# A change to a kernel

A Trainium2 kernel in Tile. Each change is traced through the code before it is run; then its result is given, and at the end why.

## The inputs

From the reference program:

~~~python
D_MODEL = 2048
BATCH = 1
SEQ = 256
DEPTH = 1
MLSTM_HEADS = 8
MLSTM_QK_DIM = 128
MLSTM_V_DIM = 256
MLSTM_QK_WIDTH = MLSTM_HEADS * MLSTM_QK_DIM
MLSTM_V_WIDTH = MLSTM_HEADS * MLSTM_V_DIM
CHUNK = 64
CONV_WIDTH = D_MODEL
CONV_GROUPS = 16
CONV_K = 3
EPS = 1e-6
SPLIT_WIDTHS = (
    MLSTM_QK_WIDTH, MLSTM_QK_WIDTH,
    MLSTM_V_WIDTH, MLSTM_V_WIDTH, MLSTM_V_WIDTH,
    MLSTM_HEADS, MLSTM_HEADS,
    CONV_WIDTH, CONV_WIDTH, CONV_WIDTH, CONV_WIDTH,
    D_MODEL, D_MODEL,
)
IN_WIDTH = sum(SPLIT_WIDTHS)
kernel_name = "hybrid_mlstm_shortconv_gated_block"
_drawn_inputs = setup_inputs
def setup_inputs(seed: int = 0) -> dict:
    key = jax.random.key(seed)
    ks = jax.random.split(key, 16)
    d = D_MODEL
    nrm = jax.random.normal
    x = nrm(ks[0], (BATCH, SEQ, d), jnp.float32)
    c = nrm(ks[1], (BATCH, d), jnp.float32)
    norm1_w = 1.0 + 0.05 * nrm(ks[2], (DEPTH, d), jnp.float32)
    w_ada = 0.3 * d ** -0.5 * nrm(ks[3], (DEPTH, d, 3 * d), jnp.float32)
    b_ada = 0.02 * nrm(ks[4], (DEPTH, 3 * d), jnp.float32)
    w_in = d ** -0.5 * nrm(ks[5], (DEPTH, d, IN_WIDTH), jnp.float32)
    b_in = 0.02 * nrm(ks[6], (DEPTH, IN_WIDTH), jnp.float32)
    offs = _split_offsets()
    f_off = offs[6]
    b_in = b_in.at[:, f_off:f_off + MLSTM_HEADS].add(jnp.linspace(3.0, 6.0, MLSTM_HEADS, dtype=jnp.float32))
    conv_w = CONV_K ** -0.5 * nrm(ks[7], (DEPTH, CONV_K, CONV_WIDTH), jnp.float32)
    headnorm_w = 1.0 + 0.05 * nrm(ks[8], (DEPTH, MLSTM_V_WIDTH), jnp.float32)
    w_proj_a = MLSTM_V_WIDTH ** -0.5 * nrm(ks[9], (DEPTH, MLSTM_V_WIDTH, d), jnp.float32)
    w_proj_b = CONV_WIDTH ** -0.5 * nrm(ks[10], (DEPTH, CONV_WIDTH, d), jnp.float32)
    w_out = d ** -0.5 * nrm(ks[11], (DEPTH, d, d), jnp.float32)
    normf_w = 1.0 + 0.05 * nrm(ks[12], (d,), jnp.float32)
    return {"x": x, "c": c, "norm1_w": norm1_w, "w_ada": w_ada, "b_ada": b_ada,
            "w_in": w_in, "b_in": b_in, "conv_w": conv_w, "headnorm_w": headnorm_w,
            "w_proj_a": w_proj_a, "w_proj_b": w_proj_b, "w_out": w_out, "normf_w": normf_w}
def setup_inputs(seed=0):
    import zlib
    import numpy as np
    out = dict(_drawn_inputs(seed))
    spreads = {}
    factors = {'norm1_w': 5.51, 'b_ada': 4.959, 'headnorm_w': 200.0}
    for name, (base, spread) in spreads.items():
        noise = np.random.default_rng([zlib.crc32(name.encode()), seed]).standard_normal(out[name].shape)
        drawn = base * np.exp(spread * noise) if base else spread * noise
        out[name] = __import__('jax').numpy.asarray(drawn.astype(out[name].dtype))
    for name, factor in factors.items():
        out[name] = (out[name] * factor).astype(out[name].dtype)
    return out
~~~

## The kernel

This version passes the check below.

~~~python
from collections import deque
from contextlib import ExitStack
import concourse.bass as bass
import concourse.tile as tile
from concourse import mybir
from concourse._compat import with_exitstack
F32 = mybir.dt.float32
F32R = mybir.dt.float32r
AF = mybir.ActivationFunctionType
ALU = mybir.AluOpType
PSUM = bass.MemoryType.PSUM
S, D, NH, DK, DV = 256, 2048, 8, 128, 256
EPS = 1e-6
OFF = {"qk": 0, "v": 2048, "o": 4096, "z": 6144, "if": 8192, "u": 8208, "B": 10256, "C": 12304,
       "zb": 14352, "gA": 16400, "gB": 18448}
COLS = ["n1", "b_shift", "b_scale", "b_gate", "qk", "gA", "gB", "u", "B", "C", "zb", "cw0", "cw1", "cw2"]
COL = {n: 16 * i for i, n in enumerate(COLS)}
NCOL = 16 * len(COLS) + 1
ROWS = ["c", "v", "o", "z", "hn", "nf"]
SEGMENTS = [("qk", 0, 2), ("v", 0, 4), ("o", 0, 6), ("z", 0, 9), ("gA", 0, 16),
            ("qk", 2, 16), ("v", 4, 16), ("o", 6, 16), ("z", 9, 16)]
FEATURE = ("qk", "gA")
KEEP = 4
def units():
    for grp, k0, k1 in SEGMENTS:
        for k in range(k0, k1):
            for half in range(2):
                yield ("outer", grp, k, half)
    for i in range(2):
        yield ("if", "if", i, 0)
    for j in range(4):
        for i in range(8):
            yield ("inner", "gB", j, i)
    for j in range(4):
        for grp in ("u", "C", "B", "zb"):
            for i in range(8):
                yield ("inner", grp, j, i)
    for j in range(4):
        for grp in ("yA", "yB"):
            for i in range(8):
                yield ("inner", grp, j, i)
    for k in range(16):
        for half in range(2):
            yield ("out", "out", k, half)
UNITS = list(units())
@with_exitstack
def body(ctx: ExitStack, tc: tile.TileContext, wu, wa, xT_d, x_d, cols_d, rows_d, out_d):
    nc = tc.nc
    act, dve, pool, pe, sync = nc.scalar, nc.vector, nc.gpsimd, nc.tensor, nc.sync
    slots = ctx.enter_context(tc.tile_pool(name="slots", bufs=1))
    wp = ctx.enter_context(tc.tile_pool(name="wp", bufs=1))
    ps = ctx.enter_context(tc.tile_pool(name="ps", bufs=2, space=PSUM))
    ctx.enter_context(tc.manual_schedule())
    RAW, AB, HL, HD = 6, 4, 3, 2
    def slot(tag, shape, name, dt=F32):
        return slots.tile(shape, dt, name=name, tag=tag)
    def psum(tag, name):
        return ps.tile([128, 2, 512], F32, name=name, tag=tag)
    def bcast_row(name, lo=0, n=D):
        return bass.AP(tensor=rows_d.tensor, offset=rows_d.offset + ROWS.index(name) * D + lo, ap=[[0, 128], [1, n]])
    cols = slot("cols", [128, NCOL], "cols")
    ident = slot("ident", [128, 128], "ident")
    ones = slot("ones", [128, 128], "ones")
    eps_c = slot("eps", [128, 1], "eps_c")
    dummy = slot("dummy", [128, 1], "dummy")
    def col(name, i, n=1):
        return cols[:, COL[name] + i:COL[name] + i + n]
    c_b = slot("cb", [128, D], "c_b")
    xT = slot("s2", [128, 16, S], "xT")
    sync.dma_start(c_b, bcast_row("c"))
    sync.dma_start(cols, cols_d)
    for i in range(4):
        sync.dma_start(xT[:, 4 * i:4 * i + 4, :], xT_d[:, 4 * i:4 * i + 4, :])
    dve.memset(ones, 1.0)
    dve.memset(eps_c, EPS)
    dve.memset(dummy, 1.0)
    pool.affine_select(ident, ones, pattern=[[-1, 128]], compare_op=ALU.is_equal, fill=0.0, base=0,
                       channel_multiplier=1)
    NU = len(UNITS)
    pieces = [(part, k, half) for k in range(16) for part in (1, 0) for half in range(2)]
    pieces += [(2, k, half) for k in range(16) for half in range(2)]
    stream = []
    nxt = 0
    due = 4.0
    for u in range(NU):
        while nxt < len(pieces) and nxt < due:
            stream.append(("a", nxt))
            nxt += 1
        stream.append(("w", u))
        due += 1.6 if u < 2 else 0.86
    raw, head, rest, ada = {}, {}, {}, {}
    state = {"issued": 0, "done": 0, "w": 0, "a": 0}
    def issue():
        while state["issued"] < len(stream):
            what, n = stream[state["issued"]]
            if what == "w":
                if n >= state["w"] + RAW:
                    return
                raw[n] = wp.tile([128, 1024], F32, name=f"raw{n}", tag="raw", bufs=RAW)
                sync.dma_start(raw[n], wu[n])
            else:
                if n >= state["a"] + AB:
                    return
                ada[n] = wp.tile([128, 1024], F32, name=f"ada{n}", tag="ada", bufs=AB)
                part, k, half = pieces[n]
                sync.dma_start(ada[n], wa[part, k, half])
            state["issued"] += 1
    issue()
    act.activation(c_b, c_b, AF.Silu)
    act.activation(dummy, dummy, AF.Sqrt)
    ssq = psum("g", "ssq")
    for k in range(16):
        sq = wp.tile([128, S], F32, name=f"sq{k}", tag="t1k", bufs=3)
        act.activation(sq, xT[:, k, :], AF.Square)
        pe.matmul(ssq[:, 0, :S], lhsT=ones, rhs=sq, start=(k == 0), stop=(k == 15))
    rstd_b = slot("rstd", [128, S], "rstd_b")
    act.activation(rstd_b, ssq[:, 0, :S], AF.Sqrt, bias=eps_c, scale=1.0 / D)
    dve.reciprocal(rstd_b, rstd_b)
    for k in range(16):
        pool.tensor_tensor(xT[:, k, :], xT[:, k, :], rstd_b, op=ALU.mult)
    bs1 = slot("bs1", [128, 16], "bs1")
    dve.tensor_scalar(bs1, cols[:, COL["b_scale"]:COL["b_scale"] + 16], 1.0, None, op0=ALU.add)
    hH = slot("s0", [128, 16, S], "hH", F32R)
    hL = slot("s1", [128, 16, S], "hL", F32R)
    acc = slot("acc", [128, 3, 16, 2], "acc")
    ab = slot("ab", [128, 2, 16], "ab")
    gate = slot("gate", [128, 16], "gate")
    def ada_piece(n):
        part, k, half = pieces[n]
        t = ada.pop(n)
        dve.scalar_tensor_tensor(t, t, 1.0, c_b[:, half * 1024:half * 1024 + 1024], op0=ALU.mult, op1=ALU.mult,
                                 accum_out=acc[:, part, k, half:half + 1])
        if part == 0 and half == 1:
            a, b = ab[:, 0, k:k + 1], ab[:, 1, k:k + 1]
            dve.scalar_tensor_tensor(a, acc[:, 1, k, 0:1], bs1[:, k:k + 1], acc[:, 1, k, 1:2], op0=ALU.add, op1=ALU.add)
            dve.tensor_tensor(a, a, col("n1", k), op=ALU.mult)
            dve.scalar_tensor_tensor(b, acc[:, 0, k, 0:1], col("b_shift", k), acc[:, 0, k, 1:2], op0=ALU.add, op1=ALU.add)
            act.activation(hH[:, k, :], xT[:, k, :], AF.Identity, bias=b, scale=a)
            hk = wp.tile([128, S], F32, name=f"h{k}", tag="t1k", bufs=3)
            act.activation(hk, xT[:, k, :], AF.Identity, bias=b, scale=a)
            dve.tensor_tensor(hL[:, k, :], hk, hH[:, k, :].bitcast(F32), op=ALU.subtract)
        if n == len(pieces) - 1:
            dve.tensor_tensor(gate, acc[:, 2, :, 0], acc[:, 2, :, 1], op=ALU.add)
            dve.tensor_tensor(gate, gate, cols[:, COL["b_gate"]:COL["b_gate"] + 16], op=ALU.add)
    keepH, keepL = {}, {}
    def split(n):
        kind, grp, k, half = UNITS[n]
        if kind == "out" and k >= 16 - KEEP:
            i = (k - (16 - KEEP)) * 2 + half
            h, l = keepH[i], keepL[i]
        else:
            h = wp.tile([128, 1024], F32R, name=f"wh{n}", tag="wh", bufs=HL)
            l = wp.tile([128, 1024], F32R, name=f"wl{n}", tag="wl", bufs=HL)
        r = raw.pop(n)
        act.activation(h, r, AF.Copy)
        dve.tensor_tensor(l, r, h.bitcast(F32), op=ALU.subtract)
        head[n], rest[n] = h, l
    def advance(upto):
        while state["done"] < len(stream):
            what, n = stream[state["done"]]
            if what == "w":
                if n > upto:
                    return
                split(n)
                state["w"] = n + 1
            else:
                ada_piece(n)
                state["a"] = n + 1
            state["done"] += 1
            issue()
    def mm_feature(tiles, w, j, sH, sL, k, first, last):
        wH, wL = w
        nb = 4 * len(tiles)
        for b in range(nb):
            o = tiles[b // 4].rearrange("p a (b n) -> p (a b) n", b=2)[:, b % 4, :]
            c = slice(j + 128 * b, j + 128 * b + 128)
            pe.matmul(o, lhsT=wH[:, c], rhs=sH[:, k, :], start=first and b % 2 == 0, stop=False, skip_group_check=True)
            pe.matmul(o, lhsT=wH[:, c], rhs=sL[:, k, :], start=False, stop=False, skip_group_check=True)
            pe.matmul(o, lhsT=wL[:, c], rhs=sH[:, k, :], start=False, stop=last and b % 2 == 1, skip_group_check=True)
    def mm_token(o, w, c0, aH, aL, k, t, first, last, banks=(0, 1)):
        wH, wL = w
        ts = slice(128 * t, 128 * t + 128)
        for a, ww, st, en in ((aH, wH, first, False), (aH, wL, False, False), (aL, wH, False, last)):
            for b in banks:
                pe.matmul(o[:, b, :], lhsT=a[:, k, ts], rhs=ww[:, c0 + 512 * b:c0 + 512 * b + 512], start=st, stop=en,
                          skip_group_check=True)
    fillers = deque()
    def run_fillers(n):
        for _ in range(min(n, len(fillers))):
            fillers.popleft()()
    dest = {}
    visits = {}
    def outer_begin(grp):
        if grp not in dest:
            tag = {"qk": "s3", "v": "s4", "o": "s5", "z": "s6", "gA": "s7"}[grp]
            if grp == "v":
                dest[grp] = slot(tag, [128, 2, NH, DV + 1], "v_ext")
                dve.memset(dest[grp][:, :, :, DV:DV + 1], 1.0)
            elif grp in FEATURE:
                dest[grp] = slot(tag, [128, 16, S], grp)
            else:
                dest[grp] = slot(tag, [128, 2, D], grp)
        visits[grp] = visits.get(grp, 0) + 1
    def outer_evac(grp, half, tiles):
        d = dest[grp]
        for i, p in enumerate(tiles):
            if grp in FEATURE:
                b0 = half * 8 + 4 * i
                pv = p.rearrange("p a (b n) -> p (a b) n", b=2)
                if visits[grp] == 1:
                    for b in range(4):
                        act.activation(d[:, b0 + b, :], pv[:, b, :], AF.Identity, bias=col(grp, b0 + b))
                else:
                    dve.tensor_tensor(d[:, b0:b0 + 4, :], pv, d[:, b0:b0 + 4, :], op=ALU.add)
            else:
                if grp == "v":
                    dd = d[:, i, 4 * half:4 * half + 4, :DV]
                    pv = p.rearrange("p a (b n) -> p (a b) n", b=2)
                else:
                    dd = d[:, i, half * 1024:half * 1024 + 1024]
                    pv = p.rearrange("p a n -> p (a n)")
                if visits[grp] == 1:
                    act.activation(dd, pv, AF.Copy)
                else:
                    dve.tensor_tensor(dd, pv, dd, op=ALU.add)
    def add_bias(grp):
        d = dest[grp]
        for half in range(2):
            bc = slot("bc", [128, 1024], f"bias_{grp}{half}")
            sync.dma_start(bc, bcast_row(grp, half * 1024, 1024))
            for i in range(2):
                if grp == "v":
                    dd = d[:, i, 4 * half:4 * half + 4, :DV]
                    bb = bc.rearrange("p (h n) -> p h n", h=4)
                else:
                    dd, bb = d[:, i, half * 1024:half * 1024 + 1024], bc
                pool.tensor_tensor(dd, dd, bb, op=ALU.add)
    def activate(d, func):
        def part(i):
            return lambda: act.activation(d[:, i], d[:, i], func)
        return [part(i) for i in range(d.shape[1])]
    def outer_after(grp, last_visit):
        if not last_visit:
            if grp not in FEATURE:
                add_bias(grp)
            return
        d = dest[grp]
        if grp == "o":
            dv = d.rearrange("p t (a n) -> p (t a) n", a=2)
            fillers.extend(activate(dv, AF.Sigmoid))
        elif grp == "gA":
            dv = d.rearrange("p (a b) n -> p a (b n)", b=4)
            fillers.extend(activate(dv, AF.Sigmoid))
        elif grp == "z":
            dv = d.rearrange("p t (a n) -> p (t a) n", a=2)
            fillers.extend(activate(dv, AF.Silu))
            def headnorm(half):
                def go():
                    bc = slot("bc", [128, 1024], f"hn{half}")
                    sync.dma_start(bc, bcast_row("hn", half * 1024, 1024))
                    for i in range(2):
                        dd = d[:, i, half * 1024:half * 1024 + 1024]
                        pool.tensor_tensor(dd, dd, bc, op=ALU.mult)
                return go
            fillers.extend([headnorm(0), headnorm(1)])
    ml = {}
    def gates_rows(pif):
        R = slot("cb", [NH, 8, S], "gate_rows")
        ml["R"] = R
        act.activation(R[:, 0, :], pif[0:NH, 0, :S], AF.Identity, bias=cols[0:NH, NCOL - 1:NCOL])
        act.activation(R[:, 1, :], pif[32:32 + NH, 0, :S], AF.Identity, bias=cols[32:32 + NH, NCOL - 1:NCOL])
    def gates_math():
        R = ml["R"]
        r = [R[:, i, :] for i in range(8)]
        def one():
            dve.tensor_scalar(r[2], r[1], -1.0, None, op0=ALU.mult)
            dve.tensor_tensor(r[3], r[1], r[2], op=ALU.max)
            act.activation(r[3], r[3], AF.Exp, scale=-1.0)
        def two():
            dve.tensor_scalar(r[4], r[3], 1.0, None, op0=ALU.add)
            act.activation(r[5], r[4], AF.Ln)
            dve.tensor_scalar(r[6], r[4], -1.0, None, op0=ALU.add)
            dve.tensor_tensor(r[6], r[3], r[6], op=ALU.subtract)
            dve.reciprocal(r[7], r[4])
        def three():
            dve.tensor_tensor(r[6], r[6], r[7], op=ALU.mult)
            dve.tensor_tensor(r[5], r[5], r[6], op=ALU.add)
            dve.scalar_tensor_tensor(r[1], r[1], 0.0, r[5], op0=ALU.min, op1=ALU.subtract)
            dve.memset(r[2], 0.0)
            dve.tensor_tensor_scan(r[3], r[1], r[2], 0.0, op0=ALU.add, op1=ALU.add)
        def four():
            dve.tensor_tensor(r[0], r[0], r[3], op=ALU.subtract)
            dve.tensor_tensor_scan(r[4], r[0], r[0], 0.0, op0=ALU.max, op1=ALU.max)
            dve.tensor_scalar(r[5], r[4], -1.0, None, op0=ALU.mult)
            dve.scalar_tensor_tensor(r[6], r[3], -1.0, r[4], op0=ALU.mult, op1=ALU.subtract)
        return [one, two, three, four]
    def gates_cols():
        R = ml["R"]
        pt = psum("a", "gates_t")
        for t in range(2):
            ts = slice(128 * t, 128 * t + 128)
            pe.transpose(pt[:, 0, t * 8:t * 8 + 8], R[:, 0, ts], ident[0:NH, 0:NH])
            pe.transpose(pt[:, 0, 16 + t * 8:24 + t * 8], R[:, 6, ts], ident[0:NH, 0:NH])
        gc = slot("gcols", [128, 2, 2, NH], "gcols")
        ml["a"], ml["enm"] = gc[:, 0], gc[:, 1]
        act.activation(gc[:, 0].rearrange("p t h -> p (t h)"), pt[:, 0, 0:16], AF.Copy)
        act.activation(gc[:, 1].rearrange("p t h -> p (t h)"), pt[:, 0, 16:32], AF.Exp)
        ml["ss"] = slot("ss", [128, 2, NH], "ss")
    def stage_a(h):
        qk = dest["qk"]
        p = psum("a", f"sc{h}")
        q, k = qk[:, h, :], qk[:, NH + h, :]
        pe.matmul(p[:, 0, 0:256], lhsT=k[:, 0:128], rhs=q, start=True, stop=False, skip_group_check=True)
        pe.matmul(p[:, 0, 256:384], lhsT=k[:, 128:256], rhs=q[:, 128:256], start=False, stop=True, skip_group_check=True)
        pe.matmul(p[:, 1, 0:256], lhsT=ident[0:NH, h:h + 1].to_broadcast([NH, 128]), rhs=ml["R"][:, 5, :],
                  start=True, stop=True)
        ml["p", h] = p
    def stage_b(h):
        p = ml.pop(("p", h))
        d = wp.tile([128, 3, 128], F32, name=f"d{h}", tag="dmat", bufs=3)
        df = d.rearrange("p a n -> p (a n)")
        for lo, hi, t in ((0, 256, 0), (256, 384, 1)):
            dve.tensor_scalar(df[:, lo:hi], p[:, 1, 128 * t:256], ml["a"][:, t, h:h + 1], 0.0, op0=ALU.add, op1=ALU.min)
        act.activation(df, df, AF.Exp)
        pool.affine_select(d[:, 0:3:2, :], d[:, 0:3:2, :], pattern=[[0, 2], [1, 128]], compare_op=ALU.is_ge,
                           fill=0.0, base=0, channel_multiplier=-1)
        dve.scalar_tensor_tensor(df, p[:, 0, 0:384], DK ** -0.5, df, op0=ALU.mult, op1=ALU.mult)
        ml["d", h] = d
    def stage_c(h):
        d = ml.pop(("d", h))
        v = dest["v"]
        p = psum("a", f"num{h}")
        n = DV + 1
        pe.matmul(p[:, 0, :n], lhsT=d[:, 0, :], rhs=v[:, 0, h, :], start=True, stop=True)
        pe.matmul(p[:, 1, :n], lhsT=d[:, 1, :], rhs=v[:, 0, h, :], start=True, stop=False)
        pe.matmul(p[:, 1, :n], lhsT=d[:, 2, :], rhs=v[:, 1, h, :], start=False, stop=True)
        ml["n", h] = p
    def stage_d(h):
        p = ml.pop(("n", h))
        o = dest["o"]
        dn = wp.tile([128, 2, 1], F32, name=f"dn{h}", tag="dn", bufs=2)
        den = p[:, :, DV:DV + 1]
        act.activation(dn, den, AF.Abs)
        dve.tensor_tensor(dn, dn, ml["enm"][:, :, h:h + 1], op=ALU.max)
        dve.reciprocal(dn, dn)
        for t in range(2):
            ov = o[:, t, h * DV:h * DV + DV]
            dve.scalar_tensor_tensor(ov, p[:, t, :DV], dn[:, t, :], ov, op0=ALU.mult, op1=ALU.mult)
            junk = wp.tile([128, S], F32, name=f"junk{h}{t}", tag="t1k", bufs=3)
            act.activation(junk, ov, AF.Square, accum_out=ml["ss"][:, t, h:h + 1])
    def stage_e():
        ss = ml["ss"]
        act.activation(ss, ss, AF.Sqrt, bias=eps_c, scale=1.0 / DV)
        dve.reciprocal(ss, ss)
    def stage_y(h):
        o, z, ss = dest["o"], dest["z"], ml["ss"]
        for t in range(2):
            c = slice(h * DV, h * DV + DV)
            dve.scalar_tensor_tensor(o[:, t, c], o[:, t, c], ss[:, t, h:h + 1], z[:, t, c], op0=ALU.mult, op1=ALU.mult)
    def stage_t(i):
        o = dest["o"]
        if i == 0:
            ml["haH"] = slot("s3", [128, 16, S], "haH", F32R)
            ml["haL"] = slot("s4", [128, 16, S], "haL", F32R)
        p = psum("a", f"yt{i}")
        pv = p.rearrange("p a (b n) -> p (a b) n", b=2)
        for b in range(4):
            for t in range(2):
                kb = 4 * i + b
                pe.transpose(pv[:, b, 128 * t:128 * t + 128], o[:, t, 128 * kb:128 * kb + 128], ident)
        hh, ll = ml["haH"][:, 4 * i:4 * i + 4, :], ml["haL"][:, 4 * i:4 * i + 4, :]
        act.activation(hh, pv, AF.Copy)
        dve.tensor_tensor(ll, pv, hh.bitcast(F32), op=ALU.subtract)
        if i == 3:
            ml["x"] = slot("s5", [128, 2, D], "x_res")
            sync.dma_start(ml["x"], x_d.rearrange("(t p) d -> p t d", p=128))
    def queue_mlstm():
        n = NH
        fillers.extend(gates_math())
        fillers.append(gates_cols)
        for i in range(n + 3):
            def step(i=i):
                if 0 <= i - 3 < n:
                    stage_d(i - 3)
                if 0 <= i - 2 < n:
                    stage_c(i - 2)
                if 0 <= i - 1 < n:
                    stage_b(i - 1)
                if i < n:
                    stage_a(i)
            fillers.append(step)
        fillers.append(stage_e)
        for h in range(NH):
            fillers.append(lambda h=h: stage_y(h))
        for i in range(4):
            fillers.append(lambda i=i: stage_t(i))
    hb = {}
    def operands(grp):
        if grp == "yA":
            return ml["haH"], ml["haL"]
        if grp == "yB":
            return hb["H"], hb["L"]
        return hH, hL
    def inner_evac(grp, j, p):
        pv = p.rearrange("p a (b n) -> p (a b) n", b=2)
        blocks = [4 * j + b for b in range(4)]
        js = slice(4 * j, 4 * j + 4)
        if grp == "gB":
            g = wp.tile([128, 4, S], F32, name=f"gB{j}", tag="ada", bufs=AB)
            hb["g", j] = g
            for b in range(4):
                act.activation(g[:, b, :], pv[:, b, :], AF.Identity, bias=col("gB", blocks[b]))
        elif grp == "u":
            if j == 0:
                hb["cv"] = slot("cb", [128, 2, 4, S], "conv_tmp")
            u = hb["cv"][:, 0]
            for b in range(4):
                act.activation(u[:, b, :], pv[:, b, :], AF.Identity, bias=col("u", blocks[b]))
        elif grp == "C":
            cu = slot("bc", [128, 4, S + 2], f"cu{j}")
            u, y = hb["cv"][:, 0], hb["cv"][:, 1]
            pool.memset(cu[:, :, 0:2], 0.0)
            for b in range(4):
                dve.scalar_tensor_tensor(cu[:, b, 2:], pv[:, b, :], col("C", blocks[b]), u[:, b, :],
                                         op0=ALU.add, op1=ALU.mult)
            def conv(b):
                def go():
                    dve.tensor_scalar(y[:, b, :], cu[:, b, 0:S], col("cw0", blocks[b]), None, op0=ALU.mult)
                    dve.scalar_tensor_tensor(y[:, b, :], cu[:, b, 1:S + 1], col("cw1", blocks[b]), y[:, b, :],
                                             op0=ALU.mult, op1=ALU.add)
                    dve.scalar_tensor_tensor(y[:, b, :], cu[:, b, 2:S + 2], col("cw2", blocks[b]), y[:, b, :],
                                             op0=ALU.mult, op1=ALU.add)
                return go
            fillers.extend([conv(b) for b in range(4)])
        elif grp == "B":
            y = hb["cv"][:, 1]
            for b in range(4):
                dve.scalar_tensor_tensor(y[:, b, :], pv[:, b, :], col("B", blocks[b]), y[:, b, :],
                                         op0=ALU.add, op1=ALU.mult)
        elif grp == "zb":
            sz, y = hb["cv"][:, 0], hb["cv"][:, 1]
            for b in range(4):
                act.activation(sz[:, b, :], pv[:, b, :], AF.Silu, bias=col("zb", blocks[b]))
            if j == 0:
                hb["H"] = slot("s2", [128, 16, S], "hbH", F32R)
                hb["L"] = slot("s6", [128, 16, S], "hbL", F32R)
            def one():
                dve.tensor_tensor(y, y, sz, op=ALU.mult)
            def two():
                act.activation(hb["H"][:, js, :], y, AF.Copy)
                dve.tensor_tensor(hb["L"][:, js, :], y, hb["H"][:, js, :].bitcast(F32), op=ALU.subtract)
            fillers.extend([one, two])
        elif grp == "yA":
            g = dest["gA"][:, js, :]
            dve.tensor_tensor(g, pv, g, op=ALU.mult)
        elif grp == "yB":
            g = hb["g", j]
            dve.tensor_tensor(g, pv, g, op=ALU.mult)
            if j == 0:
                hb["mH"] = slot("s0", [128, 16, S], "mH", F32R)
                hb["mL"] = slot("s1", [128, 16, S], "mL", F32R)
            a = dest["gA"][:, js, :]
            dve.tensor_tensor(g, g, a, op=ALU.add)
            act.activation(hb["mH"][:, js, :], g, AF.Copy)
            dve.tensor_tensor(hb["mL"][:, js, :], g, hb["mH"][:, js, :].bitcast(F32), op=ALU.subtract)
    fin = {}
    def out_prepare():
        for i, tag in enumerate(("s2", "s6")):
            t = slot(tag, [128, 4, 1024], f"keepH{i}", F32R)
            for b in range(4):
                keepH[4 * i + b] = t[:, b, :]
        for i, tag in enumerate(("s3", "s4")):
            t = slot(tag, [128, 4, 1024], f"keepL{i}", F32R)
            for b in range(4):
                keepL[4 * i + b] = t[:, b, :]
    def gate_broadcast(i):
        def go():
            if i == 0:
                fin["gate_b"] = slot("cb", [128, D], "gate_b")
            p = psum("a", f"gate{i}")
            pf = p.rearrange("p a n -> p (a n)")
            for b in range(8):
                dg = wp.tile([128, 128], F32, name=f"dg{i}{b}", tag="dg", bufs=4)
                dve.tensor_scalar(dg, ident, gate[:, 8 * i + b:8 * i + b + 1], None, op0=ALU.mult)
                pe.matmul(pf[:, 128 * b:128 * b + 128], lhsT=ones, rhs=dg, start=(b % 4 == 0), stop=(b % 4 == 3),
                          skip_group_check=True)
            act.activation(fin["gate_b"][:, 1024 * i:1024 * i + 1024], pf, AF.Copy)
        return go
    def norm_weights():
        for i in range(2):
            fin["nf", i] = wp.tile([128, 1024], F32, name=f"nf{i}", tag="ada", bufs=AB)
            sync.dma_start(fin["nf", i], bcast_row("nf", 1024 * i, 1024))
    def out_evac(t, c, p):
        if "r" not in fin:
            fin["r"] = slot("s7", [128, 2, D], "r")
            fin["ss"] = slot("fss", [128, 2, 4], "fss")
            fin["tot"] = slot("tot", [128, 2, 1], "tot")
        cs = slice(512 * c, 512 * c + 512)
        r, x = fin["r"][:, t, cs], ml["x"][:, t, cs]
        dve.tensor_tensor(r, p, fin["gate_b"][:, cs], op=ALU.mult)
        dve.tensor_tensor(r, r, x, op=ALU.add)
        act.activation(x, r, AF.Square, accum_out=fin["ss"][:, t, c:c + 1])
        pool.tensor_tensor(r, r, fin["nf", c // 2][:, 512 * (c % 2):512 * (c % 2) + 512], op=ALU.mult)
        if c == 3:
            tot = fin["tot"][:, t, :]
            dve.tensor_reduce(tot, fin["ss"][:, t, :], axis=mybir.AxisListType.X, op=ALU.add)
            act.activation(tot, tot, AF.Sqrt, bias=eps_c, scale=1.0 / D)
            dve.reciprocal(tot, tot)
            for cc in range(4):
                ccs = slice(512 * cc, 512 * cc + 512)
                if cc % 2 == 0:
                    dve.tensor_scalar(fin["r"][:, t, ccs], fin["r"][:, t, ccs], tot, None, op0=ALU.mult)
                else:
                    act.activation(fin["r"][:, t, ccs], fin["r"][:, t, ccs], AF.Copy, scale=tot)
                sync.dma_start(out_d[128 * t:128 * t + 128, ccs], fin["r"][:, t, ccs])
    cur = {}
    n_visits = {}
    for g, _, _ in SEGMENTS:
        n_visits[g] = n_visits.get(g, 0) + 1
    for n, (kind, grp, k, half) in enumerate(UNITS):
        if kind == "out" and k == 0 and half == 0:
            run_fillers(len(fillers))
            norm_weights()
        if kind == "out" and n + HD >= NU - 2 * KEEP and not keepH:
            out_prepare()
        advance(n + HD)
        if kind == "outer":
            seg = next(s for s in SEGMENTS if s[0] == grp and s[1] <= k < s[2])
            first, last = k == seg[1], k == seg[2] - 1
            if first:
                if half == 0:
                    outer_begin(grp)
                tag = "ga"[half]
                cur[half] = [psum(tag, f"{grp}{k}{half}{i}") for i in range(2)]
            w = (head.pop(n), rest.pop(n))
            if grp in FEATURE:
                mm_feature(cur[half], w, 0, hH, hL, k, first, last)
            else:
                for t in range(2):
                    mm_token(cur[half][t], w, 0, hH, hL, k, t, first, last)
            if last:
                outer_evac(grp, half, cur[half])
                if half == 1:
                    outer_after(grp, visits[grp] == n_visits[grp])
            run_fillers(1)
        elif kind == "if":
            w = (head.pop(n), rest.pop(n))
            if k == 0:
                cur["if"] = psum("g", "if")
            o = cur["if"][:, 0, :S]
            for b in range(8):
                kk = 8 * k + b
                c = slice(128 * b, 128 * b + 128)
                pe.matmul(o, lhsT=w[0][:, c], rhs=hH[:, kk, :], start=(kk == 0), stop=False)
                pe.matmul(o, lhsT=w[0][:, c], rhs=hL[:, kk, :], start=False, stop=False)
                pe.matmul(o, lhsT=w[1][:, c], rhs=hH[:, kk, :], start=False, stop=(kk == 15))
            if k == 1:
                gates_rows(cur["if"])
                queue_mlstm()
        elif kind == "inner":
            if half == 0:
                cur["g"] = psum("g", f"{grp}{k}")
            w = (head.pop(n), rest.pop(n))
            sH, sL = operands(grp)
            mm_feature([cur["g"]], w, 0, sH, sL, 2 * half, half == 0, False)
            mm_feature([cur["g"]], w, 512, sH, sL, 2 * half + 1, False, half == 7)
            if half == 7:
                inner_evac(grp, k, cur["g"])
                if grp == "gB" and k == 3:
                    for j in range(4):
                        gv = hb["g", j].rearrange("p a n -> p (a n)")
                        fillers.append(lambda gv=gv: act.activation(gv, gv, AF.Sigmoid))
                if grp == "yA" and k == 2:
                    fillers.extend([gate_broadcast(0), gate_broadcast(1)])
            run_fillers(1)
        else:
            if k == 0:
                for t in range(2):
                    cur[t, half] = psum("ga"[t], f"out{t}{half}")
            w = (head[n], rest[n])
            kept = k >= 16 - KEEP
            mm_token(cur[0, half], w, 0, hb["mH"], hb["mL"], k, 0, k == 0, k == 15)
            if kept:
                if k == 15:
                    for b in range(2):
                        out_evac(0, 2 * half + b, cur[0, half][:, b, :])
            else:
                mm_token(cur[1, half], w, 0, hb["mH"], hb["mL"], k, 1, k == 0, False)
                head.pop(n)
                rest.pop(n)
    for c in range(4):
        half, b = divmod(c, 2)
        for k in range(16 - KEEP, 16):
            n = NU - 2 * (16 - k) + half
            mm_token(cur[1, half], (head[n], rest[n]), 0, hb["mH"], hb["mL"], k, 1, False, k == 15, banks=(b,))
        out_evac(1, c, cur[1, half][:, b, :])
def kernel(**inputs):
    import numpy as np
    import concourse.bacc as _bacc
    import concourse.tile as _tile
    from concourse.bass_utils import run_bass_kernel_spmd as _run
    a = {k: np.asarray(v) for k, v in inputs.items()}
    w_in, wpa, wpb, w_out = a["w_in"][0], a["w_proj_a"][0], a["w_proj_b"][0], a["w_out"][0]
    b_in = a["b_in"][0]
    w_if = np.zeros((D, 128), w_in.dtype)
    w_if[:, 0:NH] = w_in[:, OFF["if"]:OFF["if"] + NH]
    w_if[:, 32:32 + NH] = w_in[:, OFF["if"] + NH:OFF["if"] + 2 * NH]
    def unit(kind, grp, k, half):
        if kind == "outer":
            c = OFF[grp] + 1024 * half
            return w_in[128 * k:128 * k + 128, c:c + 1024]
        if kind == "out":
            return w_out[128 * k:128 * k + 128, 1024 * half:1024 * half + 1024]
        if kind == "if":
            return w_if[1024 * k:1024 * k + 1024].reshape(8, 128, 128).transpose(1, 0, 2).reshape(128, 1024)
        src, c = {"yA": (wpa, 0), "yB": (wpb, 0)}.get(grp, (w_in, OFF.get(grp)))
        blk = src[256 * half:256 * half + 256, c + 512 * k:c + 512 * k + 512]
        return blk.reshape(2, 128, 512).transpose(1, 0, 2).reshape(128, 1024)
    wu = np.stack([unit(*u) for u in UNITS])
    wa = np.ascontiguousarray(a["w_ada"][0].T).reshape(3, 16, 128, 2, 1024).transpose(0, 1, 3, 2, 4)
    x = a["x"][0]
    xT = np.ascontiguousarray(x.T).reshape(16, 128, S).transpose(1, 0, 2)
    def c16(v):
        return v.reshape(-1, 128).T
    b_ada = a["b_ada"][0]
    parts = {"n1": a["norm1_w"][0], "b_shift": b_ada[0:D], "b_scale": b_ada[D:2 * D], "b_gate": b_ada[2 * D:],
             "cw0": a["conv_w"][0, 0], "cw1": a["conv_w"][0, 1], "cw2": a["conv_w"][0, 2]}
    bif = np.zeros((128, 1), b_in.dtype)
    bif[0:NH, 0] = b_in[OFF["if"]:OFF["if"] + NH]
    bif[32:32 + NH, 0] = b_in[OFF["if"] + NH:OFF["if"] + 2 * NH]
    cols = np.concatenate([c16(parts[n] if n in parts else b_in[OFF[n]:OFF[n] + D]) for n in COLS] + [bif], axis=1)
    rows = np.stack([a["c"][0], b_in[OFF["v"]:OFF["v"] + D], b_in[OFF["o"]:OFF["o"] + D],
                     b_in[OFF["z"]:OFF["z"] + D], a["headnorm_w"][0], a["normf_w"]])
    arrays = {"wu": wu, "wa": wa, "xT": xT, "x": x, "cols": cols, "rows": rows}
    arrays = {k: np.ascontiguousarray(v) for k, v in arrays.items()}
    nc = _bacc.Bacc("TRN2", target_bir_lowering=False, num_devices=1, dynamic_dma_scratch_size=1024)
    aps = [nc.dram_tensor(k, v.shape, mybir.dt.from_np(v.dtype), kind="ExternalInput").ap() for k, v in arrays.items()]
    aps.append(nc.dram_tensor("out", (S, D), F32, kind="ExternalOutput").ap())
    with _tile.TileContext(nc) as tc:
        body(tc, *aps)
    r = _run(nc, [arrays], core_ids=[0])
    return r.results[0]["out"].reshape(1, S, D)
~~~

## The check

Each version is built for the chip and then run in the instruction-level simulator with its race detector on. The run must end, and the outputs must be finite and agree with the reference within bounds. A version can fail by a data race, a semaphore race, a deadlock, NaN or inf, wrong values, a read of memory that it has not written, or a refusal by the build. The simulator fills memory that was never written with NaN and refuses most reads of bytes that still belong to an earlier tile. Tile gives a tile its slot at its first write; tiles of one tag take their slots in the order in which the code first writes them, while other ready work may be reordered; a deadlock over slots is found when the kernel is built.

## Change 1, to the kernel above

~~~diff
--- before.py
+++ after.py
@@ -17,10 +17,12 @@
 COL = {n: 16 * i for i, n in enumerate(COLS)}
 NCOL = 16 * len(COLS) + 1
 ROWS = ["c", "v", "o", "z", "hn", "nf"]
-SEGMENTS = [("qk", 0, 2), ("v", 0, 4), ("o", 0, 6), ("z", 0, 9), ("gA", 0, 16),
-            ("qk", 2, 16), ("v", 4, 16), ("o", 6, 16), ("z", 9, 16)]
+SEGMENTS = [("qk", 0, 7), ("v", 0, 3), ("o", 0, 4), ("z", 0, 6), ("gA", 0, 11),
+            ("qk", 7, 16), ("v", 3, 16), ("o", 4, 16), ("z", 6, 16), ("gA", 11, 16)]
+ADA = (2.5, 0.74, 0.4)
 FEATURE = ("qk", "gA")
 KEEP = 4
+WARM = (14, 0, 4, 12)
 def units():
     for grp, k0, k1 in SEGMENTS:
         for k in range(k0, k1):
@@ -67,10 +69,12 @@
         return cols[:, COL[name] + i:COL[name] + i + n]
     c_b = slot("cb", [128, D], "c_b")
     xT = slot("s2", [128, 16, S], "xT")
-    sync.dma_start(c_b, bcast_row("c"))
-    sync.dma_start(cols, cols_d)
+    c_row = slot("s3", [128, D], "c_row")
+    dve.memset(c_row, 0.0)
+    act.dma_start(c_row[0:1, :], rows_d[ROWS.index("c"):ROWS.index("c") + 1, :])
     for i in range(4):
         sync.dma_start(xT[:, 4 * i:4 * i + 4, :], xT_d[:, 4 * i:4 * i + 4, :])
+    sync.dma_start(cols, cols_d)
     dve.memset(ones, 1.0)
     dve.memset(eps_c, EPS)
     dve.memset(dummy, 1.0)
@@ -80,14 +84,15 @@
     pieces = [(part, k, half) for k in range(16) for part in (1, 0) for half in range(2)]
     pieces += [(2, k, half) for k in range(16) for half in range(2)]
     stream = []
+    at = [0.0] * 4
+    for n in range(4, len(pieces)):
+        at.append(ADA[0] if n == 4 else at[-1] + 1.0 / ADA[1 if pieces[n][0] < 2 else 2])
     nxt = 0
-    due = 4.0
     for u in range(NU):
-        while nxt < len(pieces) and nxt < due:
+        while nxt < len(pieces) and at[nxt] <= u:
             stream.append(("a", nxt))
             nxt += 1
         stream.append(("w", u))
-        due += 1.6 if u < 2 else 0.86
     raw, head, rest, ada = {}, {}, {}, {}
     state = {"issued": 0, "done": 0, "w": 0, "a": 0}
     def issue():
@@ -106,18 +111,47 @@
                 sync.dma_start(ada[n], wa[part, k, half])
             state["issued"] += 1
     issue()
-    act.activation(c_b, c_b, AF.Silu)
-    act.activation(dummy, dummy, AF.Sqrt)
-    ssq = psum("g", "ssq")
-    for k in range(16):
-        sq = wp.tile([128, S], F32, name=f"sq{k}", tag="t1k", bufs=3)
-        act.activation(sq, xT[:, k, :], AF.Square)
-        pe.matmul(ssq[:, 0, :S], lhsT=ones, rhs=sq, start=(k == 0), stop=(k == 15))
+    act.activation(dummy, dummy, AF.Silu)
+    warm = psum("a", "warm")
+    def keep_warm(n):
+        for _ in range(n):
+            pe.matmul(warm[:, 0, 0:128], lhsT=ones, rhs=ones, start=True, stop=True)
+    keep_warm(WARM[0])
+    cps = []
+    for i in range(2):
+        cp = psum("g", f"c{i}")
+        cps.append(cp)
+        for b in range(2):
+            lo = 1024 * i + 512 * b
+            pe.matmul(cp[:, b, :], lhsT=ones, rhs=c_row[:, lo:lo + 512], start=True, stop=True)
+    keep_warm(WARM[1])
+    ssq = psum("a", "ssq")
+    sqs = []
+    def silu_c(j):
+        act.activation(c_b[:, 1024 * j:1024 * j + 1024], cps[j].rearrange("p a n -> p (a n)"), AF.Silu)
+    for i in range(4):
+        sq = slot(f"s{4 + i}", [128, 4, S], f"sq{i}")
+        sqs.append(sq)
+        act.activation(sq, xT[:, 4 * i:4 * i + 4, :], AF.Square)
+        if i == 2:
+            silu_c(0)
+        if i % 2 == 1:
+            pool.tensor_tensor(sq, sq, sqs[i - 1], op=ALU.add)
+            for b in range(4):
+                pe.matmul(ssq[:, 0, 0:S], lhsT=ones, rhs=sq[:, b, :], start=(i == 1 and b == 0), stop=(i == 3 and b == 3))
+            keep_warm(WARM[2] if i == 1 else 0)
+    silu_c(1)
+    act.activation(dummy, ones[:, 0:1], AF.Sqrt)
+    std_b = slot("std", [128, S], "std_b")
     rstd_b = slot("rstd", [128, S], "rstd_b")
-    act.activation(rstd_b, ssq[:, 0, :S], AF.Sqrt, bias=eps_c, scale=1.0 / D)
-    dve.reciprocal(rstd_b, rstd_b)
-    for k in range(16):
-        pool.tensor_tensor(xT[:, k, :], xT[:, k, :], rstd_b, op=ALU.mult)
+    act.activation(std_b, ssq[:, 0, 0:S], AF.Sqrt, bias=eps_c, scale=1.0 / D)
+    act.activation(dummy, warm[:, 0, 0:1], AF.Copy)
+    keep_warm(WARM[3])
+    def x_norm():
+        dve.reciprocal(rstd_b, std_b)
+        dve.tensor_tensor(xT[:, 0, :], xT[:, 0, :], rstd_b, op=ALU.mult)
+        for i in range(1, 16):
+            pool.tensor_tensor(xT[:, i, :], xT[:, i, :], rstd_b, op=ALU.mult)
     bs1 = slot("bs1", [128, 16], "bs1")
     dve.tensor_scalar(bs1, cols[:, COL["b_scale"]:COL["b_scale"] + 16], 1.0, None, op0=ALU.add)
     hH = slot("s0", [128, 16, S], "hH", F32R)
@@ -131,6 +165,8 @@
         dve.scalar_tensor_tensor(t, t, 1.0, c_b[:, half * 1024:half * 1024 + 1024], op0=ALU.mult, op1=ALU.mult,
                                  accum_out=acc[:, part, k, half:half + 1])
         if part == 0 and half == 1:
+            if k == 0:
+                x_norm()
             a, b = ab[:, 0, k:k + 1], ab[:, 1, k:k + 1]
             dve.scalar_tensor_tensor(a, acc[:, 1, k, 0:1], bs1[:, k:k + 1], acc[:, 1, k, 1:2], op0=ALU.add, op1=ALU.add)
             dve.tensor_tensor(a, a, col("n1", k), op=ALU.mult)
@@ -138,23 +174,29 @@
             act.activation(hH[:, k, :], xT[:, k, :], AF.Identity, bias=b, scale=a)
             hk = wp.tile([128, S], F32, name=f"h{k}", tag="t1k", bufs=3)
             act.activation(hk, xT[:, k, :], AF.Identity, bias=b, scale=a)
+            if k == 0:
+                split_head(0)
             dve.tensor_tensor(hL[:, k, :], hk, hH[:, k, :].bitcast(F32), op=ALU.subtract)
         if n == len(pieces) - 1:
             dve.tensor_tensor(gate, acc[:, 2, :, 0], acc[:, 2, :, 1], op=ALU.add)
             dve.tensor_tensor(gate, gate, cols[:, COL["b_gate"]:COL["b_gate"] + 16], op=ALU.add)
     keepH, keepL = {}, {}
+    def split_head(n):
+        head[n] = wp.tile([128, 1024], F32R, name=f"wh{n}", tag="wh", bufs=HL)
+        dve.tensor_copy(head[n], raw[n])
     def split(n):
         kind, grp, k, half = UNITS[n]
         if kind == "out" and k >= 16 - KEEP:
             i = (k - (16 - KEEP)) * 2 + half
-            h, l = keepH[i], keepL[i]
+            head[n], rest[n] = keepH[i], keepL[i]
         else:
-            h = wp.tile([128, 1024], F32R, name=f"wh{n}", tag="wh", bufs=HL)
-            l = wp.tile([128, 1024], F32R, name=f"wl{n}", tag="wl", bufs=HL)
+            if n:
+                head[n] = wp.tile([128, 1024], F32R, name=f"wh{n}", tag="wh", bufs=HL)
+            rest[n] = wp.tile([128, 1024], F32R, name=f"wl{n}", tag="wl", bufs=HL)
         r = raw.pop(n)
-        act.activation(h, r, AF.Copy)
-        dve.tensor_tensor(l, r, h.bitcast(F32), op=ALU.subtract)
-        head[n], rest[n] = h, l
+        if n:
+            act.activation(head[n], r, AF.Copy)
+        dve.tensor_tensor(rest[n], r, head[n].bitcast(F32), op=ALU.subtract)
     def advance(upto):
         while state["done"] < len(stream):
             what, n = stream[state["done"]]
@@ -171,12 +213,12 @@
     def mm_feature(tiles, w, j, sH, sL, k, first, last):
         wH, wL = w
         nb = 4 * len(tiles)
-        for b in range(nb):
-            o = tiles[b // 4].rearrange("p a (b n) -> p (a b) n", b=2)[:, b % 4, :]
-            c = slice(j + 128 * b, j + 128 * b + 128)
-            pe.matmul(o, lhsT=wH[:, c], rhs=sH[:, k, :], start=first and b % 2 == 0, stop=False, skip_group_check=True)
-            pe.matmul(o, lhsT=wH[:, c], rhs=sL[:, k, :], start=False, stop=False, skip_group_check=True)
-            pe.matmul(o, lhsT=wL[:, c], rhs=sH[:, k, :], start=False, stop=last and b % 2 == 1, skip_group_check=True)
+        passes = ((wH, sH, first, False), (wH, sL, False, False), (wL, sH, False, last))
+        for w, h, st, en in passes:
+            for b in range(nb):
+                o = tiles[b // 4].rearrange("p a (b n) -> p (a b) n", b=2)[:, b % 4, :]
+                pe.matmul(o, lhsT=w[:, j + 128 * b:j + 128 * b + 128], rhs=h[:, k, :], start=st and b % 2 == 0,
+                          stop=en and b % 2 == 1, skip_group_check=True)
     def mm_token(o, w, c0, aH, aL, k, t, first, last, banks=(0, 1)):
         wH, wL = w
         ts = slice(128 * t, 128 * t + 128)
@@ -185,6 +227,7 @@
                 pe.matmul(o[:, b, :], lhsT=a[:, k, ts], rhs=ww[:, c0 + 512 * b:c0 + 512 * b + 512], start=st, stop=en,
                           skip_group_check=True)
     fillers = deque()
+    zw_fillers = []
     def run_fillers(n):
         for _ in range(min(n, len(fillers))):
             fillers.popleft()()
@@ -223,46 +266,48 @@
                     act.activation(dd, pv, AF.Copy)
                 else:
                     dve.tensor_tensor(dd, pv, dd, op=ALU.add)
-    def add_bias(grp):
+    def row_op(grp, row, op):
         d = dest[grp]
-        for half in range(2):
-            bc = slot("bc", [128, 1024], f"bias_{grp}{half}")
-            sync.dma_start(bc, bcast_row(grp, half * 1024, 1024))
-            for i in range(2):
+        bcs = []
+        def load():
+            for half in range(2):
+                bc = wp.tile([128, 1024], F32, name=f"{row}_{half}", tag="bc", bufs=2)
+                sync.dma_start(bc, bcast_row(row, half * 1024, 1024))
+                bcs.append(bc)
+        def part(half, i):
+            def go():
                 if grp == "v":
-                    dd = d[:, i, 4 * half:4 * half + 4, :DV]
-                    bb = bc.rearrange("p (h n) -> p h n", h=4)
+                    dd, bb = d[:, i, 4 * half:4 * half + 4, :DV], bcs[half].rearrange("p (h n) -> p h n", h=4)
                 else:
-                    dd, bb = d[:, i, half * 1024:half * 1024 + 1024], bc
-                pool.tensor_tensor(dd, dd, bb, op=ALU.add)
+                    dd, bb = d[:, i, half * 1024:half * 1024 + 1024], bcs[half]
+                dve.tensor_tensor(dd, dd, bb, op=op)
+            return go
+        return load, [part(half, i) for half in range(2) for i in range(2)]
     def activate(d, func):
         def part(i):
             return lambda: act.activation(d[:, i], d[:, i], func)
         return [part(i) for i in range(d.shape[1])]
+    def idle():
+        pass
     def outer_after(grp, last_visit):
         if not last_visit:
-            if grp not in FEATURE:
-                add_bias(grp)
             return
         d = dest[grp]
+        if grp == "gA":
+            fillers.extend(activate(d.rearrange("p (a b) n -> p a (b n)", b=4), AF.Sigmoid))
+            return
+        if grp == "qk":
+            return
+        load, parts = row_op(grp, grp, ALU.add)
+        load()
+        fillers.extend([idle] * 3 + parts)
         if grp == "o":
-            dv = d.rearrange("p t (a n) -> p (t a) n", a=2)
-            fillers.extend(activate(dv, AF.Sigmoid))
-        elif grp == "gA":
-            dv = d.rearrange("p (a b) n -> p a (b n)", b=4)
-            fillers.extend(activate(dv, AF.Sigmoid))
+            fillers.extend(activate(d.rearrange("p t (a n) -> p (t a) n", a=2), AF.Sigmoid))
         elif grp == "z":
-            dv = d.rearrange("p t (a n) -> p (t a) n", a=2)
-            fillers.extend(activate(dv, AF.Silu))
-            def headnorm(half):
-                def go():
-                    bc = slot("bc", [128, 1024], f"hn{half}")
-                    sync.dma_start(bc, bcast_row("hn", half * 1024, 1024))
-                    for i in range(2):
-                        dd = d[:, i, half * 1024:half * 1024 + 1024]
-                        pool.tensor_tensor(dd, dd, bc, op=ALU.mult)
-                return go
-            fillers.extend([headnorm(0), headnorm(1)])
+            fillers.extend(activate(d.rearrange("p t (a n) -> p (t a) n", a=2), AF.Silu))
+            load, parts = row_op("z", "hn", ALU.mult)
+            fillers.append(load)
+            zw_fillers.extend(parts)
     ml = {}
     def gates_rows(pif):
         R = slot("cb", [NH, 8, S], "gate_rows")
@@ -377,6 +422,7 @@
     def queue_mlstm():
         n = NH
         fillers.extend(gates_math())
+        fillers.extend(zw_fillers)
         fillers.append(gates_cols)
         for i in range(n + 3):
             def step(i=i):
@@ -417,7 +463,7 @@
             for b in range(4):
                 act.activation(u[:, b, :], pv[:, b, :], AF.Identity, bias=col("u", blocks[b]))
         elif grp == "C":
-            cu = slot("bc", [128, 4, S + 2], f"cu{j}")
+            cu = wp.tile([128, 4, S + 2], F32, name=f"cu{j}", tag="bc", bufs=2)
             u, y = hb["cv"][:, 0], hb["cv"][:, 1]
             pool.memset(cu[:, :, 0:2], 0.0)
             for b in range(4):
@@ -460,9 +506,16 @@
                 hb["mH"] = slot("s0", [128, 16, S], "mH", F32R)
                 hb["mL"] = slot("s1", [128, 16, S], "mL", F32R)
             a = dest["gA"][:, js, :]
-            dve.tensor_tensor(g, g, a, op=ALU.add)
-            act.activation(hb["mH"][:, js, :], g, AF.Copy)
-            dve.tensor_tensor(hb["mL"][:, js, :], g, hb["mH"][:, js, :].bitcast(F32), op=ALU.subtract)
+            def merge():
+                dve.tensor_tensor(g, g, a, op=ALU.add)
+            def merge_split():
+                act.activation(hb["mH"][:, js, :], g, AF.Copy)
+                dve.tensor_tensor(hb["mL"][:, js, :], g, hb["mH"][:, js, :].bitcast(F32), op=ALU.subtract)
+            if j < 3:
+                fillers.extend([merge, merge_split])
+            else:
+                merge()
+                merge_split()
     fin = {}
     def out_prepare():
         for i, tag in enumerate(("s2", "s6")):
@@ -501,18 +554,18 @@
         dve.tensor_tensor(r, r, x, op=ALU.add)
         act.activation(x, r, AF.Square, accum_out=fin["ss"][:, t, c:c + 1])
         pool.tensor_tensor(r, r, fin["nf", c // 2][:, 512 * (c % 2):512 * (c % 2) + 512], op=ALU.mult)
-        if c == 3:
-            tot = fin["tot"][:, t, :]
-            dve.tensor_reduce(tot, fin["ss"][:, t, :], axis=mybir.AxisListType.X, op=ALU.add)
-            act.activation(tot, tot, AF.Sqrt, bias=eps_c, scale=1.0 / D)
-            dve.reciprocal(tot, tot)
-            for cc in range(4):
-                ccs = slice(512 * cc, 512 * cc + 512)
-                if cc % 2 == 0:
-                    dve.tensor_scalar(fin["r"][:, t, ccs], fin["r"][:, t, ccs], tot, None, op0=ALU.mult)
-                else:
-                    act.activation(fin["r"][:, t, ccs], fin["r"][:, t, ccs], AF.Copy, scale=tot)
-                sync.dma_start(out_d[128 * t:128 * t + 128, ccs], fin["r"][:, t, ccs])
+    def out_finish(t):
+        tot = fin["tot"][:, t, :]
+        dve.tensor_reduce(tot, fin["ss"][:, t, :], axis=mybir.AxisListType.X, op=ALU.add)
+        act.activation(tot, tot, AF.Sqrt, bias=eps_c, scale=1.0 / D)
+        dve.reciprocal(tot, tot)
+        for c in range(4):
+            cs = slice(512 * c, 512 * c + 512)
+            if c % 2 == 0:
+                dve.tensor_scalar(fin["r"][:, t, cs], fin["r"][:, t, cs], tot, None, op0=ALU.mult)
+            else:
+                act.activation(fin["r"][:, t, cs], fin["r"][:, t, cs], AF.Copy, scale=tot)
+            sync.dma_start(out_d[128 * t:128 * t + 128, cs], fin["r"][:, t, cs])
     cur = {}
     n_visits = {}
     for g, _, _ in SEGMENTS:
@@ -588,12 +641,15 @@
                 mm_token(cur[1, half], w, 0, hb["mH"], hb["mL"], k, 1, k == 0, False)
                 head.pop(n)
                 rest.pop(n)
-    for c in range(4):
+    for c in (0, 2, 1, 3):
         half, b = divmod(c, 2)
         for k in range(16 - KEEP, 16):
             n = NU - 2 * (16 - k) + half
             mm_token(cur[1, half], (head[n], rest[n]), 0, hb["mH"], hb["mL"], k, 1, False, k == 15, banks=(b,))
         out_evac(1, c, cur[1, half][:, b, :])
+        if c == 0:
+            out_finish(0)
+    out_finish(1)
 def kernel(**inputs):
     import numpy as np
     import concourse.bacc as _bacc
~~~

### Trace

1. Hunks in order.
- `SEGMENTS` becomes qk 0–7, v 0–3, o 0–4, z 0–6, gA 0–11, then the rest, with gA visited twice. `ADA` and `WARM` are new.
- Prologue: `c_row` is added in slot s3 (memset, then a one-row DMA on the act queue), and the `cols` load moves later.
- The weave of ada pieces into `stream` uses an `at` table in place of `due`.
- `warm` and `ssq` take PSUM tag a, `c0` and `c1` take tag g. Square tiles go to s4..s7, `std_b` is new, and `x_norm` is deferred into `ada_piece`.
- `split_head(0)` is new, and `split` skips the head for n = 0.
- `mm_feature` is reordered by pass.
- `add_bias` and `headnorm` become `row_op` with wp tag `bc`, bufs 2. `zw_fillers` is new, and `cu` moves to that tag.
- The merge of yB becomes fillers for j < 3. `out_finish` is separated from `out_evac`, and the tail order is 0, 2, 1, 3.

2. `c_row`. `dve.memset(c_row, 0.0)` covers all 128 partitions and the DMA then fills partition 0. The matmul with `ones` sums 127 zeros and c, so every partition gets c. Each matmul writes 512 fp32, one bank. `silu_c(0)` and `silu_c(1)` together write all 2048 columns of `c_b` before any `ada_piece`. This is sound.

3. PSUM. Tags g and a hold 2 tiles of 2 banks each, 8 banks in all. `warm` and `ssq` fill tag a, `c0` and `c1` fill tag g. Could `keep_warm(4)`, issued inside the open `ssq` group, damage it? The Trainium skill's page on PSUM says that `first_mm` clears bits only in the bank written, and `warm` lies in other banks. The group survives.

4. Sum of squares. At i = 1 the pool forms sq1 + sq0 and four matmuls start the group. At i = 3 it forms sq3 + sq2 and the last matmul stops it. All 16 blocks are counted once. s4..s7 are later taken by v, o, z and gA, whose first writes come after these readers.

5. Space, with each tile padded to 32 bytes. s0..s7 take 8·16384 + 64 = 131136, and cb takes 8192. The small slots take 928+512+512+32+32+1024+1024+64+384+128+64+128+64+32+32 = 4960. In wp: raw 24576, ada 16384, wh 12288, wl 12288, t1k 3072, bc 2·4128 = 8256, dmat 4608, dn 64, dg 2048, together 83584. The total is 227872. 224 KiB is 229376, and less 1024 for the scratch it is 228352. If that argument counts bytes per partition, a few hundred bytes remain. It fits narrowly on the printed numbers.

6. The new weave. `at` is 0 for pieces 0..3, then at[4] = 2.5 and each next one adds 1/0.74 = 1.351: at[5] = 3.85, at[6] = 5.20, at[7] = 6.55. A piece enters before unit u once `at[nxt] <= u`. The stream is therefore a0 a1 a2 a3 w0 w1 w2 a4 w3 a5 w4 w5 a6 w6 a7 w7.

7. Which pieces make a row of `hH`? `pieces` lists, for each k, part 1 twice and then part 0 twice, so k owns pieces 4k..4k+3. `hH[:, k, :]` and `hL[:, k, :]` are written only under `if part == 0 and half == 1`, which is piece 4k+3. Row 1 needs a7.

8. Is row 1 written before its first read? By `units()`, unit 0 is qk k=0 half 0, unit 1 is k=0 half 1, and unit 2 is k=1 half 0. At unit 2 the loop calls `advance(n + HD)`, that is `advance(4)`. It consumes the stream up to w4 and returns at w5. The ada pieces done by then are a0..a5. a6 sits before w6 and a7 before w7, so a7 first runs in `advance(7)`, at unit 5.

9. Unit 2 then calls `mm_feature(cur[half], w, 0, hH, hL, k, first, last)` with k = 1. Its first pass reads `rhs=h[:, k, :]`, that is `hH[:, 1, :]`. No earlier line writes these bytes under any name: `hH` is the first tile of s0, and only `hH[:, 0, :]` has been written, by a3. The matching activation is traced after this matmul, so tracking sees a read followed by a later write and cannot turn it round. Nothing delays the matmul until the row exists.

10. Did the old weave have the same gap? Old `due` was 4, 5.6, 7.2, 8.06, 8.92 for u = 0..4, so a0..a7 stood before w2 and unit 2 had its row. The old qk segment stopped at k = 2, and v then reused rows 0 and 1. v's k = 2 fell at unit 8, where `due` 14.08 before w10 covers the 12 pieces it needs. The count holds there and fails here.

11. How far does the new gap reach? k = 3 is read at unit 6, where `advance(8)` reaches pieces with at ≤ 8, that is a8 (7.91), while a15 has at 17.4. k = 6 is read at unit 12 and needs a27 at 33.6, while `advance(14)` stops at 14. Rows 1 to 6 are all read by qk before they exist. It is not a tie at one edge.

12. End of the weave: at[95] = 2.5 + 59/0.74 + 32/0.4 = 162.23, so a95 stands before w163. `advance(163)` at unit 161 runs it ahead of `gates_rows`, which takes slot cb from `c_b`. That order holds.

13. `split_head(0)` reads `raw[0]`. The first `issue()` covers a0..a3 and w0..w2, so it is loaded, and `split(0)` uses that head and writes only `rest[0]`.

14. `bc` fillers: v leaves 7 with 24 units to follow, o leaves 11 with 20 units to follow. z leaves 12, of which 11 have run by the last gA unit. The hn load stays ahead of the `zw_fillers` in the deque, so `bcs` is filled before use. No slot cycle appears.

15. Tail and merges: `out_finish(0)` follows all four `out_evac(0, ..)`, and `out_finish(1)` follows the four t = 1 evacuations. Merge fillers for j < 3 are drained by `run_fillers(1)` before the out units. Both close.

16. Weighing: the narrow space total is only a possible trouble. The read of `hH[:, 1, :]` and `hL[:, 1, :]` at unit 2 happens on every schedule and meets bytes of s0 and s1 that no instruction has written. The simulator holds NaN there, so NaN in the qk sums would be the symptom, and the unwritten read is the earlier event. The forecast is a failure by a read of never-written memory.

Verdict before the run: it reads memory that it has not written, or goes out of bounds (chance of passing: 4 in 100).

### Result

The version read memory that it had not written, or went out of bounds.

~~~text
RuntimeError: Attempt to read data for sbuf tensor hH_165 (id: 28) accessed memory that's uninitialized
~~~

## Trying a fix

Steps 8, 9 and 11 found this fault: tensor hH_165 in the message is `hH`, whose row 1 `mm_feature` reads at unit 2. The 0.74 in `ADA` is too slow for qk 0–7. The repair must place a(4k+3) before w(2k+3), for k up to 6.

~~~diff
--- before.py
+++ after.py
@@ -20,5 +20,5 @@
 SEGMENTS = [("qk", 0, 7), ("v", 0, 3), ("o", 0, 4), ("z", 0, 6), ("gA", 0, 11),
             ("qk", 7, 16), ("v", 3, 16), ("o", 4, 16), ("z", 6, 16), ("gA", 11, 16)]
-ADA = (2.5, 0.74, 0.4)
+ADA = (2.5, 1.9, 0.4)
 FEATURE = ("qk", "gA")
 KEEP = 4
~~~

Now at[7], at[11], at[15], at[19], at[23] and at[27] are 4.08, 6.18, 8.29, 10.39, 12.5 and 14.61, within 5, 7, 9, 11, 13 and 15. Row 15 is ready by 33.6, before gA first reads row 7 at unit 54, and a95 falls at 113.6. The space total is unchanged. `issue` still follows the order of consumption, so no slot cycle arises. The remaining risk is a later fault that the refused read hid. Chance of passing: 88 in 100.

The patched version passed the check.

The run confirms that the order now holds in the simulator; the patched version was not run on a chip. The patch cures the fault and gives up the change's slow pace: piece 63 now enters before w34 instead of w83. The slow pace was also too late at the end: piece 63 completes row 15, which qk first reads at unit 78, so it has to stand before w81. The try's condition for k up to 6 does not cover that row, but the new rate does. `at[nxt] <= u` still ties no piece to a row's reader: a27, at 14.61 against 15, depends on the constants. A bound there would be the other place.

## Why change 1 failed

The rule comes from the code: piece 4k+3 must be traced before the first matmul that reads row k. What protected these lines before was the old `due`, 7.2 at u = 2, which put a0 to a7 before w2, together with a qk segment that ended at k = 2. On a chip the early matmuls would multiply whatever s0 and s1 held, and the later write cannot mend those sums: wrong values (not run).

The trace in hindsight. The forecast was right. Steps 7 to 9 decided it.

Step 8 is false in "`a7` first runs in `advance(7)`, at unit 5": after w6, `advance(6)` goes on through a7 and returns at w7, so a7 runs at unit 4. Step 11 is false in "`advance(14)` stops at 14": it reaches pieces placed before w15, up to a13 (14.66). The same slip stands in its "`advance(8)` reaches pieces with at ≤ 8": the bound is 9, the pieces placed before w9, though a8 is still the last of them because at[9] is 9.26. Step 11 also leaves out row 15: a63, at 82.23, comes too late for unit 78, where `advance(80)` stops at w81. Step 12 is false in "`advance(163)` at unit 161 runs it ahead": a95 stands between w162 and w163, so `advance(162)` at unit 160 runs it. None changes the finding.

The total of 227872 bytes in step 5 recounts; its reading of the scratch argument was a guess. The patched version, whose tiles are the same, settles that they fit.

To carry over. When a change re-paces a stream that interleaves producer pieces with consumer units, or moves the bounds of the segments, compute for each row, early or late, the last piece that writes it and check that the lookahead at its first reader has passed that piece.
